# A change to a kernel

A Trainium2 kernel in raw Bass. Each change is traced through the code before it is run; then its result is given, and at the end why.

## The inputs

From the reference program:

~~~python
D_MODEL = 1024
BATCH = 1
SEQ = 256
DEPTH = 2
DEC_BATCH = 8
DEC_SEQ = 4
PAST_LEN = 1024
PAGE_SIZE = 128
C_CONV = 512
CONV_W = 31
N_HEADS = 8
N_KV = 2
HG = N_HEADS // N_KV
HEAD_DIM = 64
CMP_LEN = 32
CMP_STRIDE = 16
CMP_HID = 64
SLC_BLK = 64
N_SEL = 16
WINDOW = 512
ROPE_THETA = 10000.0
WIN_QBLK = 128
SLC_QBLK = 64
D_FF = ((-(-8 * D_MODEL // 3) + 255) // 256) * 256
ALPHA = (2.0 * DEPTH) ** 0.25
BETA = (8.0 * DEPTH) ** -0.25
LN_EPS = 1e-5
MASK_VALUE = -1e30
FORCE_SCORE = 1e4
KV_W = N_KV * HEAD_DIM
SPLIT_SIZES = (C_CONV, C_CONV, N_HEADS * HEAD_DIM, KV_W, KV_W, KV_W, KV_W, KV_W, KV_W, 3 * N_HEADS, D_MODEL, D_MODEL)
D_IN = sum(SPLIT_SIZES)
SCALE = HEAD_DIM ** -0.5
kernel_name = 'hybrid_conformer_nsa_decode_step'
~~~

The reference program's inputs, by name, type and shape:

~~~text
x_prompt: float32 [1, 256, 1024]
x_sample: float32 [8, 4, 1024]
cache_cmp_k: float32 [2, 80, 128, 2, 64]
cache_cmp_v: float32 [2, 80, 128, 2, 64]
cache_slc_k: float32 [2, 80, 128, 2, 64]
cache_slc_v: float32 [2, 80, 128, 2, 64]
state_win_k: float32 [2, 8, 512, 2, 64]
state_win_v: float32 [2, 8, 512, 2, 64]
state_conv: float32 [2, 8, 30, 512]
page_table: int32 [8, 8]
w_in: float32 [2, 1024, 4376]
cmp_pe_k: float32 [2, 32, 64]
cmp_w1_k: float32 [2, 32, 64, 64]
cmp_w2_k: float32 [2, 64, 64]
cmp_pe_v: float32 [2, 32, 64]
cmp_w1_v: float32 [2, 32, 64, 64]
cmp_w2_v: float32 [2, 64, 64]
conv_w: float32 [2, 31, 512]
conv_b: float32 [2, 512]
conv_ln_g: float32 [2, 512]
conv_ln_b: float32 [2, 512]
w_conv_out: float32 [2, 512, 1024]
w_attn_out: float32 [2, 512, 1024]
w_o: float32 [2, 1024, 1024]
ln1_g: float32 [2, 1024]
ln1_b: float32 [2, 1024]
w_gate: float32 [2, 1024, 2816]
w_up: float32 [2, 1024, 2816]
w_down: float32 [2, 2816, 1024]
ln2_g: float32 [2, 1024]
ln2_b: float32 [2, 1024]
~~~

## The kernel

This version passes the check below. Parts that the changes do not touch are left out, as marked.

~~~python
from contextlib import ExitStack
import numpy as np
import concourse.bass as bass
from concourse import mybir
F32 = mybir.dt.float32
F32R = mybir.dt.float32r
I32 = mybir.dt.int32
ALU = mybir.AluOpType
ACT = mybir.ActivationFunctionType
AX = mybir.AxisListType.X
P = 128
DEPTH, D_MODEL, SEQ, DEC_B, DEC_T = 2, 1024, 256, 8, 4
TOK = SEQ + DEC_B * DEC_T
NEW = DEC_B * DEC_T
PAST, PAGE, POOL = 1024, 128, 80
C_CONV, CONV_W = 512, 31
N_HEADS, N_KV, HD = 8, 2, 64
HG = N_HEADS // N_KV
CMP_LEN, STRIDE, SLC_BLK, WINDOW = 32, 16, 64, 512
D_FF = 2816
ALPHA = (2.0 * DEPTH) ** 0.25
EPS = 1e-5
# ... lines 23 to 25 left out
KD = D_MODEL // P
KC = C_CONV // P
KF = D_FF // P
# ... lines 29 to 33 left out
CH_IN = 8 + 6 + 4 + 16
CH_MIX = KD
CH_WO = KD
CH_GU = 2 * KF
CH_DOWN = KF
CHUNKS = CH_IN + CH_MIX + CH_WO + CH_GU + CH_DOWN
O_MIX = CH_IN
O_WO = O_MIX + 2 * KD
O_GU = O_WO + KD
O_DOWN = O_GU + 2 * KF
OUTS = O_DOWN + KD
SLOTS = 3
PAIRS = 3
AHEAD = SLOTS + PAIRS
EARLY = 18
FIRST_GU = CH_IN + CH_MIX + CH_WO
# ... lines 50 to 106 left out
def decoder_kernel(nc, xT, consts, page_table, weights, small, w1, w2, cmp_pages, slc_pages, win, past_u,
                   yT, kv_out, p_conv_out, s_conv_out, win_out):
    with ExitStack() as ctx:
        def tile(name, *free):
            return ctx.enter_context(nc.sbuf_tensor(name, [P] + list(free), F32))
        class Signal:
            def __init__(self, name, per_layer, unit=1, ahead=True):
                self.ahead = ahead
                self.sem, self.per_layer, self.unit, self.name = ctx.enter_context(nc.semaphore(name)), per_layer, unit, name
                self.count = 0
            def __call__(self, layer, k):
                assert (-self.per_layer if self.ahead else 0) < k <= self.per_layer, (self.name, k)
                return self.sem, layer * (self.per_layer * self.unit) + (self.per_layer * self.ahead + k) * self.unit
            def up(self, instruction):
                self.count += 1
                instruction.then_inc(self.sem, self.unit)
                return self.count
            def begin(self, eng):
                eng.sem_inc(self.sem, self.per_layer * self.unit)
            def end(self):
                assert self.count == self.per_layer, (self.name, self.count, self.per_layer)
        x_hi = ctx.enter_context(nc.sbuf_tensor("x_hi", [P, KD, TOK], F32R))
        x_lo = ctx.enter_context(nc.sbuf_tensor("x_lo", [P, KD, TOK], F32R))
        res = tile("res", KD * TOK)
        sq = tile("sq", KD * TOK)
# ... lines 132 to 135 left out
        conv = hid[:, 2 * KD * TOK:2 * KD * TOK + KC * TOK].rearrange("p (k t) -> p k t", k=KC)
        hid_hi = nc.alloc_sbuf_tensor_at("hid_hi", [P, KF, TOK], F32R, offset=hid_at)
        resv = res[:, :].rearrange("p (k t) -> p k t", k=KD)
        sqv = sq[:, :].rearrange("p (k t) -> p k t", k=KD)
# ... lines 140 to 146 left out
        nsa_hi = ctx.enter_context(nc.sbuf_tensor("nsa_hi", [P, KD, 24], F32R))
# ... lines 148 to 151 left out
        sig_u = tile("sig_u", 2, TOK)
# ... lines 153 to 166 left out
        xc = sq[:, 576:1088].rearrange("p (a s n) -> p a s n", a=2, s=8)
        h1 = res[:, 0:1040].rearrange("p (s c g b n) -> p s c g b n", s=2, c=2, g=2, b=2)
        hg = res[:, 1040:2064].rearrange("p (s c g b n) -> p s c g b n", s=2, c=2, g=2, b=2)
        hs = sq[:, 1152:1664].rearrange("p (c g b n) -> p c g b n", c=2, g=2, b=2)
        gel = sq[:, 1664:2176].rearrange("p (c g b n) -> p c g b n", c=2, g=2, b=2)
        h_bias = tile("h_bias", 2)
        gates_f = res[:, 0:TOK]
        gates = tile("gates", 3, 24)
# ... lines 175 to 185 stand in the diff
        w2_sb = tile("w2_sb", 2, 64)
        wch = tile("wch", SLOTS, 8, P)
        w_hi = ctx.enter_context(nc.sbuf_tensor("w_hi", [P, PAIRS, 8, P], F32R))
        w_lo = ctx.enter_context(nc.sbuf_tensor("w_lo", [P, PAIRS, 8, P], F32R))
        tap_s = res[:, KD * TOK - KC * NEW:].rearrange("p (c b t) -> p c b t", c=KC, b=DEC_B)
        hid_lo = nc.alloc_sbuf_tensor_at("hid_lo", [P, KF, TOK], F32R, offset=nc.sbuf_base + 4 * 2 * PAGES * 2 * P)
# ... lines 192 to 194 left out
        bank = [ctx.enter_context(nc.psum_tensor("proj%d" % i, [P, 512], F32)) for i in range(2)]
        ps_s = ctx.enter_context(nc.psum_tensor("ps_s", [P, 2, 512], F32))
        ps_w = ctx.enter_context(nc.psum_tensor("ps_w", [P, 512], F32))
        ps_t = ctx.enter_context(nc.psum_tensor("ps_t", [P, 2, 512], F32))
        ps_o = ctx.enter_context(nc.psum_tensor("ps_o", [P, 512], F32))
# ... lines 200 to 206 stand in the diff
            return sm[:, SMALL[name]]
        conv_w = s("conv_w").rearrange("p (c w) -> p c w", c=KC)
        nsa = s("nsa").rearrange("p (c w) -> p c w", c=KD)
        w1_sb = gate_b.rearrange("p k t -> p (k t)")[:, 0:2 * KD * P].rearrange("p (a c w) -> p a c w", a=2, c=KD)
# ... lines 211 to 213 left out
        chunk_in = [Signal("chunk_in%d" % i, slot_loads(i, CHUNKS, SLOTS), 16) for i in range(SLOTS)]
# ... lines 215 to 221 left out
        out_done = Signal("out_done", OUTS)
        down_used = Signal("down_used", CH_DOWN - sum((8 * m + 8) % KF == 0 for m in range(CH_DOWN)))
        gates_done = Signal("gates_done", 1)
        gates_turned = Signal("gates_turned", 1)
        turned = Signal("turned", 6)
        gout_turned = Signal("gout_turned", 2)
        v_turned = Signal("v_turned", 2)
# ... lines 229 to 235 stand in the diff
        gsum_done = Signal("gsum_done", 2)
        gt_done = Signal("gt_done", 2)
        gpv_done = Signal("gpv_done", 2)
        us_done = Signal("us_done", 8)
        ut_done = Signal("ut_done", 8)
        upv_done = Signal("upv_done", 8)
        out_read = [Signal("out_read%d" % i, OUTS // 2) for i in range(2)]
        ACT_ORDER, DVE_ORDER, POOL_ORDER = 256, 512, 64
        act_order = Signal("act_order", ACT_ORDER)
        gates_act = Signal("gates_act", 1)
        conv_hi_ready = Signal("conv_hi_ready", 1)
        attn_hi_ready = Signal("attn_hi_ready", 2)
        hid_hi_ready = Signal("hid_hi_ready", KF)
        gates_read = Signal("gates_read", 1)
        xc_ready = Signal("xc_ready", 1)
        hi_ready = Signal("hi_ready", CHUNKS)
        bias_half = Signal("bias_half", 1)
        x_hi_ready = Signal("x_hi_ready", 3 * KD)
        v_ready = Signal("v_ready", 2)
        h1_ready = Signal("h1_ready", 5)
# ... lines 256 to 262 stand in the diff
        gwin_ready = Signal("gwin_ready", 2)
        gexp2 = Signal("gexp2", 2)
        gpt_act = Signal("gpt_act", 2)
        uexp = Signal("uexp", 8)
        upt_ready = Signal("upt_ready", 8)
        ax_ready = Signal("ax_ready", 2)
        x_ready = Signal("x_ready", 2 * KD)
        ffn_tanh = Signal("ffn_tanh", KF)
        dve_order = Signal("dve_order", DVE_ORDER)
        conv_ready = Signal("conv_ready", 1)
        roped = Signal("roped", 6)
        qs_ready = Signal("qs_ready", 1)
# ... lines 275 to 282 stand in the diff
        x_sum = Signal("x_sum", 1)
        hid_lo_ready = Signal("hid_lo_ready", KF)
        conv_lo_ready = Signal("conv_lo_ready", 1)
        attn_lo_ready = Signal("attn_lo_ready", 2)
        pool_order = Signal("pool_order", POOL_ORDER)
        lo_ready = Signal("lo_ready", CHUNKS)
        conv_s_ready = Signal("conv_s_ready", 1)
        conv_act = Signal("conv_act", 1)
# ... lines 291 to 471 left out
                def do(i):
                    pool.wait_ge(*pool_order(layer, pool_order.up(i)))
# ... lines 474 to 488 left out
        def _(pe):
# ... lines 490 to 495 left out
            def start_out(layer, o):
                assert o == state["out"]
                state["out"] += 1
                pe.wait_ge(*out_read[o % 2](layer, o // 2))
                return bank[o % 2][:, 0:TOK]
            def project_x(layer, o, j, first):
                ps = start_out(layer, o)
                pe.wait_ge(*lo_ready(layer, j + 1))
                hi, lo = w_hi[:, j % PAIRS], w_lo[:, j % PAIRS]
                for kb in range(KD):
                    if first is not None:
                        pe.wait_ge(*x_lo_ready(layer, first + kb + 1))
                    mm(ps, hi[:, kb], x_hi[:, kb], start=kb == 0, stop=False)
                    mm(ps, lo[:, kb], x_hi[:, kb], start=False, stop=False)
                    last = mm(ps, hi[:, kb], x_lo[:, kb], start=False, stop=kb == KD - 1)
                out_done.up(last)
            def down(layer, n):
                ps = start_out(layer, O_DOWN + n)
                for kb in range(KF):
                    if n == 0:
                        pe.wait_ge(*hid_lo_ready(layer, kb + 1))
                    blk = n * KF + kb
                    j = CHUNKS - CH_DOWN + blk // 8
                    if blk % 8 == 0 or kb == 0:
                        pe.wait_ge(*lo_ready(layer, j + 1))
                    hi, lo = w_hi[:, j % PAIRS, blk % 8], w_lo[:, j % PAIRS, blk % 8]
                    mm(ps, hi, hid_hi[:, kb], start=kb == 0, stop=False)
                    mm(ps, lo, hid_hi[:, kb], start=False, stop=False)
                    last = mm(ps, hi, hid_lo[:, kb], start=False, stop=kb == KF - 1)
                    if blk % 8 == 7 and kb < KF - 1:
                        down_used.up(last)
                out_done.up(last)
            def branch_out(layer, n):
                src_hi, src_lo = (conv_hi, conv_lo) if n < KD else (attn_hi, attn_lo)
                ps = start_out(layer, O_MIX + n)
                j = CH_IN + n // 2
                pe.wait_ge(*lo_ready(layer, j + 1))
                for kb in range(4):
                    if n == KD and kb in (0, 3):
                        pe.wait_ge(*attn_lo_ready(layer, 1 + kb // 3))
                    hi, lo = w_hi[:, j % PAIRS, 4 * (n % 2) + kb], w_lo[:, j % PAIRS, 4 * (n % 2) + kb]
                    mm(ps, hi, src_hi[:, kb], start=kb == 0, stop=False)
                    mm(ps, lo, src_hi[:, kb], start=False, stop=False)
                    last = mm(ps, hi, src_lo[:, kb], start=False, stop=kb == 3)
                out_done.up(last)
            def fill(layer):
                o = state["out"]
                if o < CH_IN:
                    project_x(layer, o, o, None)
                else:
# ... lines 546 to 557 stand in the diff
                    pe.wait_ge(*hs_ready(layer, 4))
                    for c in range(2):
                        for sp_ in range(8):
                            last = mm(ps_w[:, 32 * c:32 * c + 32], w1_sb[:, c, sp_], xc[:, c, sp_], start=sp_ == 0, stop=sp_ == 7)
                else:
# ... lines 563 to 567 left out
                    else:
                        pe.wait_ge(*hs_ready(layer, i - 1))
                    ps = (ps_t[:, 0], ps_w)[i % 2]
                    for c in range(2):
                        for sp_ in range(8):
                            moving = pg[:, slot, :, c * P + sp_ * 16:c * P + sp_ * 16 + 16]
                            last = mm(ps[:, 256 * c:256 * c + 256], w1_sb[:, c, sp_], moving, start=sp_ == 0, stop=sp_ == 7)
                h_done.up(last)
            def second(layer, i):
                pe.wait_ge(*hg_ready(layer, i + 1))
                pe.wait_ge(*cmp_ready(layer, i))
                g = hg[0:64, i % 2]
                pe.wait_ge(*gates_read(layer, 1))
                pe.sem_inc(carrier_pe, 1)
                if i == 4:
# ... lines 583 to 586 left out
                    last = mm(ps_o[0:32, 64:128], hv[:, 0:32], w2_sb[0:64, 1], start=True, stop=True)
                else:
                    for gg in range(2):
                        mm(ps_o[64 * gg:64 * gg + 64, 0:P], w2_sb[0:64, 0], g[:, 0, gg], start=True, stop=True)
                    for b in range(2):
                        for gg in range(2):
                            last = mm(ps_o[0:64, P + (2 * b + gg) * 64:P + (2 * b + gg) * 64 + 64], g[:, 1, gg, b],
# ... lines 594 to 638 left out
            def group_scores(layer, gr):
# ... lines 640 to 660 left out
                for b in range(4):
                    last = mm(ps_w[32 * b:32 * b + 32, :], qs_rot[:, 4 * gr + b], wn[:, b, 0:WINDOW], start=True, stop=True)
# ... lines 663 to 675 left out
            def group_values(layer, gr):
# ... lines 677 to 680 left out
                for i in range(13):
                    for b in range(4):
                        slot, first = pages_of(gr, b)
# ... lines 684 to 689 left out
                        last = mm(ps_o[32 * b:32 * b + 32, 0:P], sq[:, i * P + 32 * b:i * P + 32 * b + 32], v, start=i == 0, stop=i == 12)
                gpv_done.up(last)
            def group_turn(layer, gr):
                pe.wait_ge(*gcopy_ready(layer, gr + 1))
# ... lines 694 to 701 stand in the diff
                    dst = ps_o[0:24, 0:TOK]
                    mm(dst, nsa_hi[:, kb], x_hi[:, kb], start=kb == 0, stop=False)
                    mm(dst, nsa_lo[:, kb], x_hi[:, kb], start=False, stop=False)
                    last = mm(dst, nsa_hi[:, kb], x_lo[:, kb], start=False, stop=kb == KD - 1)
                gates_done.up(last)
# ... lines 707 to 709 left out
                pe.wait_ge(*gates_act(layer, 1))
                for t, end in enumerate((P, 2 * P, TOK)):
                    last = pe.transpose(ps_s[:, 0, 24 * t:24 * t + 24], gates_f[0:24, end - P:end], k("ident")[0:24, 0:24])
# ... lines 713 to 715 left out
                for c in range(2):
                    for sp_ in range(8):
                        last = mm(ps_g[:, 2 * c:2 * c + 2], w1_sb[:, c, sp_], pe_emb[c][:, sp_], start=sp_ == 0, stop=sp_ == 7)
# ... lines 719 to 724 left out
                for i in range(6):
                    if i == 0:
                        pe.wait_ge(*out_read[0](layer, 9))
                        pe.wait_ge(*out_read[1](layer, 9))
                    if i == 2:
                        pe.wait_ge(*bias_ready(layer, 1))
                    if i >= 3:
                        pe.wait_ge(*roped(layer, i - 2))
                    src = k_raw[:, i] if i < 2 else q_raw[:, i - 2]
                    turned.up(mm(turn_ps[i][:, 0:TOK], k("turn"), src, start=True, stop=True))
                pe.wait_ge(*roped(layer, 4))
                for br, src in enumerate((VSL, VWI)):
                    for t in range(HALF):
                        last = pe.transpose(ps_s[:, 0, (2 * br + t) * P:(2 * br + t) * P + P], kv[:, src, t * P:t * P + P], k("ident"))
                v_turned.up(last)
                pe.wait_ge(*roped(layer, 5))
                pe.transpose(ps_s[0:32, 1, 0:P], kv[:, VWI, SEQ:TOK], k("ident"))
                v_turned.up(pe.transpose(ps_s[0:32, 1, P:2 * P], kv[:, VSL, SEQ:TOK], k("ident")))
                compress(layer, 3)
                second(layer, 2)
                fill(layer)
                second(layer, 3)
                compress(layer, 4)
# ... lines 748 to 757 stand in the diff
                spread_done.up(last)
                pe.wait_ge(*qs_ready(layer, 1))
                steps = {"g": (group_scores, group_transpose, group_values), "u": (unit_scores, unit_transpose, unit_values)}
                group_scores(layer, 0)
                for at, (kind, n) in enumerate(JOBS):
# ... lines 763 to 774 left out
                        steps[next_kind][0](layer, m)
                    for _f in range(fills[2]):
                        fill(layer)
# ... lines 778 to 804 stand in the diff
            act.wait_ge(x_in, 16)
            now = {}
            for c in range(KD):
                nc.scalar.activation(x_hi[:, c], resv[:, c], ACT.Copy).then_inc(first_hi, 1)
            def high_part(layer, n):
                user, back = before(n, CHUNKS, PAIRS)
                act.wait_ge(*chunk_in[n % SLOTS](layer, n // SLOTS + 1))
                signal, count = last_use(user)
                act.wait_ge(*signal(layer, count - back * signal.per_layer))
                hi_ready.up(nc.scalar.activation(w_hi[:, n % PAIRS].rearrange("p k n -> p (k n)"),
                                                 wch[:, n % SLOTS].rearrange("p k n -> p (k n)"), ACT.Copy))
            def do(out, in_, func, sig=None, wait=True, **kw):
                i = nc.scalar.activation(out, in_, func, **kw)
                sig = sig or act_order
                n = sig.up(i)
                if wait:
                    act.wait_ge(*sig(now["layer"], n))
            def read_out(o, out, func, wait=False, **kw):
                act.wait_ge(*out_done(now["layer"], o + 1))
                i = nc.scalar.activation(out, bank[o % 2][:, 0:TOK], func, **kw)
                i.then_inc(out_read[o % 2].sem, 1)
            def h1_copy(layer, i):
                act.wait_ge(*h_done(layer, i + 1))
                act.wait_ge(*hs_ready(layer, i - 1))
# ... lines 829 to 831 left out
                ps = (ps_t[:, 0], ps_w)[i % 2]
                for g in range(2):
# ... lines 834 to 836 left out
                    for c in range(2):
                        do(dst[:, c], src[:, c], ACT.Copy, h1_ready if g and c else None, wait=g and c)
            def gelu_act(layer, i):
# ... lines 840 to 842 left out
                act.wait_ge(*hs_ready(layer, i + 1))
                do(gf, hsf, ACT.Square, hsq_ready)
                act.wait_ge(*hin_ready(layer, i + 1))
                do(gf, gf, ACT.Tanh, hth_ready, scale=GELU_C)
            def second_out(layer, i):
                act.wait_ge(*w2_done(layer, i + 1))
                if i == 4:
                    act.wait_ge(*us_done(layer, 0))
                    act.wait_ge(*upv_done(layer, 0))
                    for g in range(2):
                        do(kp_cmp[64 * g:64 * g + 64, 16 * g:16 * g + 16], ps_o[64 * g:64 * g + 64, 0:16], ACT.Copy, scale=0.5, wait=False)
                    do(vp_cmp[0:32].rearrange("p (g d) -> p g d", g=2)[:, 0], ps_o[0:32, 64:128], ACT.Copy,
                       scale=k("own_kv")[0:32, 0:1])
                    do(vp_cmp[0:32].rearrange("p (g d) -> p g d", g=2)[:, 1], ps_o[0:32, 64:128], ACT.Copy,
                       scale=k("own_kv")[0:32, 1:2])
                    do(vp_cmp[0:32], vp_cmp[0:32], ACT.Copy, cmp_ready, scale=0.5)
                    return
                b = 2 * i
                do(k_cmp[:, b:b + 2], ps_o[:, 0:P].rearrange("p (b n) -> p b n", b=2), ACT.Copy, scale=0.5, wait=False)
# ... lines 862 to 875 stand in the diff
                base = (u % 2) * 1056
                pr = res[:, base:base + 1024].rearrange("p (a n) -> p a n", a=4)
                pc = res[:, base + 1024:base + 1056].rearrange("p (a n) -> p a n", a=2)
                if part == 0:
                    act.wait_ge(*uneg(layer, u + 1))
                    for a in range(6):
                        v = pr[:, a, 0:n] if a < 4 else pc[:, a - 4]
                        do(v, v, ACT.Exp, uexp if a == 5 else None, wait=False, bias=top[:, a:a + 1], accum_out=total[:, a:a + 1])
# ... lines 884 to 893 left out
            def group_act(layer, gr, part):
# ... lines 895 to 900 left out
                elif part == 1:
                    act.wait_ge(*gneg2(layer, gr + 1))
                    v = res[:, C_NS:C_END]
                    do(v, v, ACT.Exp, wait=False, bias=top[:, 1:2], accum_out=total[:, 1:2])
# ... lines 905 to 915 left out
            with layers(act) as layer:
# ... lines 917 to 949 left out
                act.wait_ge(*bias_ready(layer, 1))
# ... lines 951 to 953 left out
                act.wait_ge(*out_read[0](layer, 5))
                act.wait_ge(*out_read[1](layer, 5))
                for c in range(2):
                    for g in range(2):
                        for par in range(2):
                            src = kv[64 * g:64 * g + 64, KCR + c, 0:SEQ].rearrange("p (n s q) -> p q s n", q=2, s=8)[:, par]
                            last = c and g and par
                            do(xc[64 * par:64 * par + 64, c, :, 16 * g:16 * g + 16], src, ACT.Copy, xc_ready if last else None, wait=False)
# ... lines 962 to 964 left out
                do(v_tok[:].rearrange("p a b n -> p (a b n)"), ps_s[:, 0], ACT.Copy, v_ready, wait=False)
# ... lines 966 to 970 left out
                act.wait_ge(*roped(layer, 2))
# ... lines 972 to 976 left out
                fill_out()
                second_out(layer, 3)
                h1_copy(layer, 4)
# ... lines 980 to 990 stand in the diff
                    do(conv[:, c], conv[:, c], ACT.Identity, scale=half_gb[:, c:c + 1], bias=half_gb[:, KC + c:KC + c + 1], wait=c == KC - 1)
                do(sq[:, 0:KC * TOK], conv.rearrange("p k t -> p (k t)"), ACT.Tanh, swish_ready)
                def window_out(gr):
# ... lines 994 to 999 left out
                act.wait_ge(*conv_act(layer, 1))
                do(conv_hi[:].rearrange("p k t -> p (k t)"), sq[:, 0:KC * TOK], ACT.Copy, conv_hi_ready)
                for at, (kind, n) in enumerate(JOBS):
# ... lines 1003 to 1022 left out
                    if (kind, n) in (("u", 5), ("u", 7)):
                        blocks = slice(0, 3) if n == 5 else slice(3, 4)
                        act.wait_ge(*uo_ready(layer, n + 1))
                        do(attn_hi[:, blocks], attn[:, blocks], ACT.Copy, attn_hi_ready, wait=False)
                for which in range(2):
                    if which == 0:
                        act.wait_ge(*x_sum(layer, 1))
                        do(res[:], res[:], ACT.Copy, ax_ready, scale=ALPHA)
                        for c in range(KD):
                            act.wait_ge(*mixed_ready(layer, c + 1))
# ... lines 1033 to 1040 stand in the diff
                            if i >= 2:
                                act.wait_ge(*out_read[0](layer, O_GU // 2 + i - 1))
                            do(act_t[:, i % 2], bank[0][:, 0:TOK], ACT.Tanh, ffn_tanh, wait=False, scale=0.5)
                            high_part(layer, FIRST_GU + 2 * i + PAIRS)
                            high_part(layer, FIRST_GU + 2 * i + PAIRS + 1)
                            act.wait_ge(*out_read[1](layer, O_GU // 2 + i + 1))
                            do(hid_hi[:, i], act_g[:, i % 2], ACT.Copy, hid_hi_ready, wait=False)
# ... lines 1048 to 1070 stand in the diff
            for sig in owned:
                sig.end()
# ... lines 1073 to 1079 stand in the diff
            for c in range(KD):
                dve.wait_ge(first_hi, c + 1)
                v.tensor_tensor(x_lo[:, c], resv[:, c], x_hi[:, c].bitcast(F32), ALU.subtract).then_inc(first_lo, 1)
            dve.wait_ge(zeroed, 1)
            now = {}
            def do(i, sig=None, wait=True):
                sig = sig or dve_order
                n = sig.up(i)
                if wait:
                    dve.wait_ge(*sig(now["layer"], n))
            def read_out(o, i, wait=True):
                i.then_inc(out_read[o % 2].sem, 1)
                if wait:
                    dve.wait_ge(*out_read[o % 2](now["layer"], o // 2 + 1))
            def convolve(n):
                for _ in range(n):
                    c, tap = next(now["taps"])
                    out, in_ = conv[:, c, 0:SEQ], u_p[:, c, tap:tap + SEQ]
                    if tap:
                        dve.wait_ge(*dve_order(now["layer"], now["tap_at"][c]))
# ... lines 1100 to 1107 left out
            def compress_dve(layer, i, fill=0):
# ... lines 1109 to 1121 left out
                else:
                    ps = (ps_t[:, 0], ps_w)[i % 2]
# ... lines 1124 to 1135 left out
                dve.wait_ge(*hsq_ready(layer, i + 1))
                do(v.tensor_scalar(gf, gf, 0.044715, 1.0, ALU.mult, ALU.add))
                do(v.tensor_tensor(gf, gf, hsf, ALU.mult), hin_ready)
                convolve(fill - fill // 2)
                dve.wait_ge(*hth_ready(layer, i + 1))
                dve.wait_ge(*w2_done(layer, i - 1))
                if i == 4:
                    for c in range(2):
                        at = 256 * c
                        do(v.scalar_tensor_tensor(out=hgf[:, at:at + 32], in0=gf[:, 32 * c:32 * c + 32], scalar=1.0,
# ... lines 1146 to 1164 stand in the diff
                base = (u % 2) * 1056
                pr = res[:, base:base + 1024].rearrange("p (a n) -> p a n", a=4)
                pc = res[:, base + 1024:base + 1056].rearrange("p (a n) -> p a n", a=2)
                dve.wait_ge(*us_done(layer, u + 1))
# ... lines 1169 to 1174 left out
                do(v.scalar_tensor_tensor(out=pr[:, :, 0:n], in0=src, scalar=SCALE, in1=mask, op0=ALU.mult, op1=ALU.add), wait=False)
# ... lines 1176 to 1260 left out
            with layers(dve) as layer:
# ... lines 1262 to 1288 left out
                dve.wait_ge(*gates_read(layer, 1))
# ... lines 1290 to 1293 left out
                dve.wait_ge(*bias_half(layer, 1))
# ... lines 1295 to 1299 left out
                for i in range(6):
# ... lines 1301 to 1305 left out
                    do(v.tensor_tensor(dst, dst, rope_t, ALU.add), roped)
# ... lines 1307 to 1309 left out
                for gg in range(2):
                    rows = slice(64 * gg, 64 * gg + 64)
                    for src, dst in ((q_raw, qs_raw), (q_rot, qs_rot)):
                        for hh in range(HG):
# ... lines 1314 to 1321 stand in the diff
                for gr in range(2):
                    do(v.tensor_reduce(gates_s[:, gr], gate_t[:, gr].rearrange("p h n -> p n h"), AX, ALU.add))
                outs = iter(range(18, O_MIX + KD))
                def merge(n):
                    gate = (gate_a[:, n] if n < KD else gate_b[:, n - KD])
                    o = O_MIX + n
                    dve.wait_ge(*out_done(layer, o + 1))
# ... lines 1329 to 1334 left out
                def low_attention(i, blocks):
                    dve.wait_ge(*attn_hi_ready(layer, i + 1))
# ... lines 1337 to 1370 left out
                def low_features(c, n, source):
                    dve.wait_ge(*x_hi_ready(layer, n + 1))
                    do(v.tensor_tensor(x_lo[:, c], source[:, c], x_hi[:, c].bitcast(F32), ALU.subtract), x_lo_ready, wait=False)
                for n in range(KD):
                    merge(KD + n)
                    do(v.tensor_tensor(gate_a[:, n], gate_a[:, n], gate_b[:, n], ALU.add), mixed_ready, wait=False)
# ... lines 1377 to 1379 left out
                def low_hidden(i):
                    dve.wait_ge(*hid_hi_ready(layer, i + 1))
                    do(v.tensor_tensor(hid_lo[:, i], act_g[:, i % 2], hid_hi[:, i].bitcast(F32), ALU.subtract), hid_lo_ready)
                for which in range(2):
                    if which == 1:
                        for i in range(KF):
                            o = O_GU + 2 * i
                            dve.wait_ge(*ffn_tanh(layer, i + 1))
                            read_out(o, v.scalar_tensor_tensor(out=act_g[:, i % 2], in0=act_t[:, i % 2], scalar=1.0, in1=bank[0][:, 0:TOK],
                                                               op0=ALU.add, op1=ALU.mult))
                            dve.wait_ge(*out_done(layer, o + 2))
                            read_out(o + 1, v.tensor_tensor(act_g[:, i % 2], act_g[:, i % 2], bank[1][:, 0:TOK], ALU.mult))
# ... lines 1392 to 1408 stand in the diff
            for sig in owned:
                sig.end()
def _arrange(a):
# ... lines 1412 to 1417 left out
    for l in range(DEPTH):
# ... lines 1419 to 1433 left out
        def cols(v):
# ... lines 1435 to 1483 left out
~~~

## The check

Each version is built for the chip and then run in the instruction-level simulator with its race detector on. The run must end, and the outputs must be finite and agree with the reference within bounds. A version can fail by a data race, a semaphore race, a deadlock, NaN or inf, wrong values, a read of memory that it has not written, or a refusal by the build. The simulator fills memory that was never written with NaN and refuses most reads of bytes that still belong to an earlier tile.

## Change 1, to the kernel above

~~~diff
--- before.py
+++ after.py
@@ -175,11 +175,13 @@
         gates_s = tile("gates_s", 2, 3)
         half_gb = tile("half_gb", 2 * KC)
         rstd = sig_u[:, 1]
+        sums = sig_u[:, 0]
         act_t, act_g = q_raw[:, 0:2], q_raw[:, 2:4]
         top = tile("top", 8)
         imp = tile("imp", 2, 16)
         drop = tile("drop", 16)
         eps = tile("eps", 1)
+        warm = tile("warm", 1)
         cst = tile("cst", N_CONST)
         vp_cmp = cst[:, CONST["spread"]][:, 0:P]
         sm = tile("sm", N_SMALL)
@@ -200,7 +202,8 @@
         ps_m = ps_t[:, 0, :]
         ps_g = ps_t[:, 1, :]
         turn_ps = [ps_s[:, 0, :], ps_s[:, 1, :], ps_g] * 2
-        stat_ps = [a[:, 0:TOK] for a in (ps_g, ps_m, ps_s[:, 0], ps_s[:, 1], ps_s[:, 0], ps_s[:, 1])]
+        conv_mean, conv_var = ps_g[:, 0:TOK], ps_m[:, 0:TOK]
+        seed_ps, mean_ps, square_ps = ps_g[:, 0:TOK], ps_s[:, 0, 0:TOK], ps_s[:, 1, 0:TOK]
         def k(name):
             return cst[:, CONST[name]]
         def s(name):
@@ -229,7 +232,7 @@
         bias_done = Signal("bias_done", 1)
         h_done = Signal("h_done", 5)
         w2_done = Signal("w2_done", 5)
-        stat_done = Signal("stat_done", 6)
+        stat_done = Signal("stat_done", 8)
         spread_done = Signal("spread_done", 1)
         gm_done = Signal("gm_done", 2)
         gs_done = Signal("gs_done", 2)
@@ -256,7 +259,8 @@
         hsq_ready = Signal("hsq_ready", 5)
         hth_ready = Signal("hth_ready", 5)
         cmp_ready = Signal("cmp_ready", 5)
-        squared = Signal("squared", 10)
+        squared = Signal("squared", 2 + 2 * KD)
+        mean_squared = Signal("mean_squared", 2)
         sd_ready = Signal("sd_ready", 3)
         swish_ready = Signal("swish_ready", 1)
         gexp1 = Signal("gexp1", 2)
@@ -275,8 +279,11 @@
         hs_ready = Signal("hs_ready", 5)
         hin_ready = Signal("hin_ready", 5)
         hg_ready = Signal("hg_ready", 5)
-        centered = Signal("centered", 10)
-        normed = Signal("normed", 10)
+        centered = Signal("centered", 2)
+        normed = Signal("normed", 2 + 2 * 5)
+        seed_ready = Signal("seed_ready", 2)
+        var_ready = Signal("var_ready", 2)
+        partial_ready = Signal("partial_ready", 4)
         nsa_ready = Signal("nsa_ready", 1)
         bias_ready = Signal("bias_ready", 1)
         x_lo_ready = Signal("x_lo_ready", 3 * KD)
@@ -546,12 +553,40 @@
                     if o == O_MIX:
                         pe.wait_ge(*conv_lo_ready(layer, 1))
                     branch_out(layer, o - O_MIX)
-            def statistics(layer, n, source, mean, ready):
-                ps = stat_ps[stat_done.count]
-                for kb in range(n):
+            def conv_statistics(layer, source, ps, ready):
+                for kb in range(KC):
                     ready(kb)
-                    last = mm(ps, mean, source[:, kb], start=kb == 0, stop=kb == n - 1)
+                    last = mm(ps, k("mean_c"), source[:, kb], start=kb == 0, stop=kb == KC - 1)
                 stat_done.up(last)
+            def features_summed(layer, which, kb):
+                o = (O_WO, O_DOWN)[which] + kb
+                return out_read[o % 2](layer, o // 2 + 1)
+            def seed_mean(layer, which):
+                pe.wait_ge(*features_summed(layer, which, 0))
+                stat_done.up(mm(seed_ps, k("mean_d"), resv[:, 0], start=True, stop=True))
+            def features_statistics(layer, which):
+                pe.wait_ge(*partial_ready(layer, 2 * which + 1))
+                mm(mean_ps, k("mean_d"), sums, start=True, stop=False)
+                pe.wait_ge(*partial_ready(layer, 2 * which + 2))
+                mm(square_ps, k("mean_d"), sqv[:, 0], start=True, stop=False)
+                pe.wait_ge(*features_summed(layer, which, KD - 1))
+                stat_done.up(mm(mean_ps, k("mean_d"), resv[:, KD - 1], start=False, stop=True))
+                pe.wait_ge(*squared(layer, 2 + KD * which + KD))
+                stat_done.up(mm(square_ps, k("mean_d"), sqv[:, KD - 1], start=False, stop=True))
+            def project_two(layer, o, j, first):
+                ps = [start_out(layer, o), start_out(layer, o + 1)]
+                for i in range(2):
+                    pe.wait_ge(*lo_ready(layer, j + i + 1))
+                for kb in range(KD):
+                    pe.wait_ge(*x_lo_ready(layer, first + kb + 1))
+                    last = []
+                    for i in range(2):
+                        hi, lo = w_hi[:, (j + i) % PAIRS], w_lo[:, (j + i) % PAIRS]
+                        mm(ps[i], hi[:, kb], x_hi[:, kb], start=kb == 0, stop=False)
+                        mm(ps[i], lo[:, kb], x_hi[:, kb], start=False, stop=False)
+                        last.append(mm(ps[i], hi[:, kb], x_lo[:, kb], start=False, stop=kb == KD - 1))
+                for i in range(2):
+                    out_done.up(last[i])
             def compress(layer, i):
                 if i == 4:
                     pe.wait_ge(*xc_ready(layer, 1))
@@ -694,8 +729,9 @@
                 gout_turned.up(pe.transpose(ps_o[:, P:2 * P], group_rows, k("ident")))
             with layers(pe) as layer:
                 state["out"] = 0
-                for o in range(8):
-                    project_x(layer, o, o, -KD if o == 0 else None)
+                project_two(layer, 0, 0, -KD)
+                for o in range(2, 8):
+                    project_x(layer, o, o, None)
                 pe.wait_ge(*nsa_ready(layer, 1))
                 pe.wait_ge(*uo_ready(layer, 0))
                 for kb in range(KD):
@@ -748,10 +784,10 @@
                 pe.wait_ge(*conv_ready(layer, 1))
                 pe.wait_ge(*conv_s_ready(layer, 1))
                 pe.wait_ge(*roped(layer, 6))
-                statistics(layer, KC, conv, k("mean_c"), lambda kb: None)
+                conv_statistics(layer, conv, conv_mean, lambda kb: None)
                 second(layer, 4)
                 fill(layer)
-                statistics(layer, KC, sqv, k("mean_c"), lambda kb: pe.wait_ge(*squared(layer, kb // 2 + 1)))
+                conv_statistics(layer, sqv, conv_var, lambda kb: pe.wait_ge(*squared(layer, kb // 2 + 1)))
                 pe.wait_ge(*centered(layer, 2))
                 for gr in range(2):
                     last = mm(ps_g[:, 24 * gr:24 * gr + 24], k("spread")[P - NEW:, gr * P:gr * P + P], gates[P - NEW:, 2], start=True, stop=True)
@@ -778,27 +814,25 @@
                     steps[kind][2](layer, n)
                 for n in range(KD):
                     branch_out(layer, KD + n)
-                for which in range(2):
-                    if which == 0:
-                        for n in range(KD):
-                            project_x(layer, O_WO + n, CH_IN + CH_MIX + n, 0 if n == 0 else None)
-                        first = O_WO
-                    else:
-                        for n in range(2 * KF):
-                            project_x(layer, O_GU + n, CH_IN + CH_MIX + CH_WO + n, KD if n == 0 else None)
-                        for n in range(KD):
-                            down(layer, n)
-                        first = O_DOWN
-                    def summed(kb):
-                        pe.wait_ge(*out_read[(first + kb) % 2](layer, (first + kb) // 2 + 1))
-                    statistics(layer, KD, resv, k("mean_d"), summed)
-                    statistics(layer, KD, sqv, k("mean_d"), lambda kb: pe.wait_ge(*squared(layer, 3 + 4 * which + kb // 2)))
+                project_two(layer, O_WO, CH_IN + CH_MIX, 0)
+                seed_mean(layer, 0)
+                for n in range(2, KD):
+                    project_x(layer, O_WO + n, CH_IN + CH_MIX + n, None)
+                features_statistics(layer, 0)
+                project_two(layer, O_GU, FIRST_GU, KD)
+                for n in range(2, 2 * KF):
+                    project_x(layer, O_GU + n, FIRST_GU + n, None)
+                for n in range(KD):
+                    down(layer, n)
+                    if n == 1:
+                        seed_mean(layer, 1)
+                features_statistics(layer, 1)
             for sig in (out_done, down_used, gates_turned, gout_turned, gates_done, turned, v_turned, bias_done, h_done, w2_done, stat_done, spread_done, gm_done, gs_done,
                         gsum_done, gt_done, gpv_done, us_done, ut_done, upv_done):
                 sig.end()
         @block.scalar
         def _(act):
-            owned = (act_order, conv_hi_ready, attn_hi_ready, hid_hi_ready, gates_act, hi_ready, bias_half, x_hi_ready, gates_read, xc_ready, v_ready, h1_ready, hsq_ready, hth_ready, cmp_ready, squared, sd_ready,
+            owned = (act_order, conv_hi_ready, attn_hi_ready, hid_hi_ready, gates_act, hi_ready, bias_half, x_hi_ready, gates_read, xc_ready, v_ready, h1_ready, hsq_ready, hth_ready, cmp_ready, squared, mean_squared, sd_ready,
                      swish_ready, gexp1, gwin_ready, gexp2, gpt_act, uexp, upt_ready, ax_ready, x_ready, ffn_tanh)
             for sig in owned + (out_read[0], out_read[1], kv_stored, conv_stored, win_stored):
                 sig.begin(act)
@@ -862,14 +896,27 @@
                 v = ps_o[0:64, P:3 * P].rearrange("p (b n) -> p b n", b=2)
                 do(v_misc[32:64, b:b + 2], v[0:32], ACT.Copy, scale=0.5, wait=False)
                 do(v_misc[64:95, b:b + 2], v[32:63], ACT.Copy, cmp_ready, scale=0.5)
-            def norm_sd_squares(layer, which, source, n):
-                for part in range(n // 2):
+            def conv_squares(layer):
+                for part in range(2):
                     cols = slice(2 * part * TOK, 2 * (part + 1) * TOK)
-                    act.wait_ge(*centered(layer, (4 * which - 2 if which else 0) + part + 1))
-                    do(sq[:, cols], source[:, cols], ACT.Square, squared, wait=False)
-            def norm_sd_root(layer, which):
-                act.wait_ge(*stat_done(layer, 2 * which + 2))
-                do(rstd, stat_ps[2 * which + 1], ACT.Sqrt, sd_ready, bias=eps[:, 0:1])
+                    act.wait_ge(*centered(layer, part + 1))
+                    do(sq[:, cols], conv.rearrange("p k t -> p (k t)")[:, cols], ACT.Square, squared, wait=False)
+            def features_square(layer, which, n):
+                if n:
+                    o = (O_WO, O_DOWN)[which] + n
+                    act.wait_ge(*out_read[o % 2](layer, o // 2 + 1))
+                else:
+                    act.wait_ge(*seed_ready(layer, which + 1))
+                do(sqv[:, n], resv[:, n], ACT.Square, squared, wait=False)
+            def features_mean_square(layer, which):
+                act.wait_ge(*stat_done(layer, 3 * which + 4))
+                do(sqv[:, 1], mean_ps, ACT.Square, mean_squared, wait=False)
+                do(warm[:], eps[:, 0:1], ACT.Sqrt, wait=False)
+                act.wait_ge(*var_ready(layer, which + 1))
+                do(rstd, rstd, ACT.Sqrt, sd_ready)
+            def conv_root(layer):
+                act.wait_ge(*stat_done(layer, 2))
+                do(rstd, conv_var, ACT.Sqrt, sd_ready, bias=eps[:, 0:1])
             def unit_act(layer, u, part):
                 t = u % HALF
                 n = P * (t + 1)
@@ -980,11 +1027,11 @@
                 gelu_act(layer, 4)
                 act.dma_start(p_conv_out[bass.ds(layer, 1)].rearrange("a p c t -> p (a c) t"), u_p[:, :, SEQ:SEQ + TAIL]).then_inc(conv_stored.sem, 16)
                 act.dma_start(s_conv_out[bass.ds(layer, 1)].rearrange("a p c b t -> p (a c) b t"), u_s[:]).then_inc(conv_stored.sem, 16)
-                norm_sd_squares(layer, 0, conv.rearrange("p k t -> p (k t)"), KC)
+                conv_squares(layer)
                 act.wait_ge(const_in, 16)
                 second_out(layer, 4)
                 fill_out()
-                norm_sd_root(layer, 0)
+                conv_root(layer)
                 group_act(layer, 0, 0)
                 act.wait_ge(*normed(layer, 2))
                 for c in range(KC):
@@ -1033,8 +1080,10 @@
                             do(x_hi[:, c], gate_a[:, c], ACT.Copy, x_hi_ready, wait=False)
                             if c % 2:
                                 high_part(layer, CH_IN + (KD + c) // 2 + PAIRS)
-                        for n in range(CH_IN + CH_MIX + PAIRS, CH_IN + CH_MIX + CH_WO + PAIRS):
-                            high_part(layer, n)
+                        for n in range(KD - 1):
+                            high_part(layer, CH_IN + CH_MIX + PAIRS + n)
+                            features_square(layer, 0, n)
+                        features_square(layer, 0, KD - 1)
                     else:
                         for i in range(KF):
                             act.wait_ge(*out_done(layer, O_GU + 2 * i + 1))
@@ -1048,23 +1097,29 @@
                             if i == 2:
                                 act.wait_ge(*x_lo_ready(layer, 2 * KD))
                                 do(res[:], res[:], ACT.Copy, ax_ready, scale=ALPHA)
-                        for n in range(CHUNKS - CH_DOWN + PAIRS, CHUNKS):
-                            high_part(layer, n)
-                        high_part(layer + 1, 0)
-                    norm_sd_squares(layer, 1 + which, res[:], KD)
-                    if which == 1:
-                        high_part(layer + 1, 1)
-                    norm_sd_root(layer, 1 + which)
+                        n = 0
+                        for c in range(CH_DOWN - 1):
+                            if n < KD - 1 and 8 * c + 7 >= KF * (n + 1) + 4:
+                                features_square(layer, 1, n)
+                                n += 1
+                            j = CHUNKS - CH_DOWN + PAIRS + c
+                            high_part(*((layer, j) if j < CHUNKS else (layer + 1, j - CHUNKS)))
+                        assert n == KD - 1
+                        features_square(layer, 1, KD - 1)
+                    features_mean_square(layer, which)
+                    if which == 0:
+                        high_part(layer, FIRST_GU + PAIRS - 1)
                     gn, bn = (s("g1"), s("b1")) if which == 0 else (s("g2"), s("b2"))
                     for c in range(KD):
-                        if c % 2 == 0:
-                            act.wait_ge(*normed(layer, 3 + 4 * which + c // 2))
+                        if c < 2 or c % 2 == 0:
+                            act.wait_ge(*normed(layer, 2 + 5 * which + (c + 1 if c < 2 else 2 + c // 2)))
                         do(resv[:, c], resv[:, c], ACT.Identity, x_ready, scale=gn[:, c:c + 1], bias=bn[:, c:c + 1], wait=False)
                         if c:
                             act.wait_ge(*x_ready(layer, KD * which + c))
                             do(x_hi[:, c - 1], resv[:, c - 1], ACT.Copy, x_hi_ready, wait=False)
                     act.wait_ge(*x_ready(layer, KD * which + KD))
                     do(x_hi[:, KD - 1], resv[:, KD - 1], ACT.Copy, x_hi_ready, wait=True)
+                    do(warm[:], eps[:, 0:1], ACT.Tanh, wait=False)
                 high_part(layer + 1, 2)
                 act.sem_inc(act_order.sem, ACT_ORDER - act_order.count)
                 act_order.count = ACT_ORDER
@@ -1073,7 +1128,7 @@
         @block.vector
         def _(dve):
             v = nc.vector
-            owned = (dve_order, conv_lo_ready, attn_lo_ready, hid_lo_ready, nsa_ready, bias_ready, x_lo_ready, x_sum, conv_ready, roped, qs_ready, hs_ready, hin_ready, hg_ready, centered, normed, conv_act,
+            owned = (dve_order, conv_lo_ready, attn_lo_ready, hid_lo_ready, nsa_ready, bias_ready, x_lo_ready, x_sum, conv_ready, roped, qs_ready, hs_ready, hin_ready, hg_ready, var_ready, seed_ready, partial_ready, centered, normed, conv_act,
                      spread_read, gneg1, gimp, gneg2, gp_ready, gpt_dve, gcopy_ready, go_ready, us_read, uneg, up_ready, uo_ready, mixed_ready)
             for sig in owned:
                 sig.begin(dve)
@@ -1146,19 +1201,72 @@
                                                   in1=hsf[:, 32 * c:32 * c + 32], op0=ALU.add, op1=ALU.mult), hg_ready if c else None)
                 else:
                     do(v.scalar_tensor_tensor(out=hgf, in0=gf, scalar=1.0, in1=hsf, op0=ALU.add, op1=ALU.mult), hg_ready)
-            def center(layer, which, source, n):
-                dve.wait_ge(*stat_done(layer, 2 * which + 1))
-                ps = stat_ps[2 * which]
-                for part in range(n // 2):
-                    two = source[:, 2 * part:2 * part + 2]
-                    do(v.tensor_tensor(two, two, ps.unsqueeze(1).broadcast_to([P, 2, TOK]), ALU.subtract), centered, wait=False)
-                dve.wait_ge(*centered(layer, centered.count))
-            def normalise(layer, which, source, n):
-                dve.wait_ge(*sd_ready(layer, which + 1))
+            def conv_center(layer):
+                dve.wait_ge(*stat_done(layer, 1))
+                for part in range(2):
+                    two = conv[:, 2 * part:2 * part + 2]
+                    do(v.tensor_tensor(two, two, conv_mean.unsqueeze(1).broadcast_to([P, 2, TOK]), ALU.subtract), centered, wait=False)
+                dve.wait_ge(*centered(layer, 2))
+            def conv_normalise(layer):
+                dve.wait_ge(*sd_ready(layer, 1))
                 do(v.reciprocal(rstd, rstd))
-                for part in range(n // 2):
-                    two = source[:, 2 * part:2 * part + 2]
+                for part in range(2):
+                    two = conv[:, 2 * part:2 * part + 2]
                     do(v.tensor_tensor(two, two, rstd.unsqueeze(1).broadcast_to([P, 2, TOK]), ALU.mult), normed, wait=False)
+            def features_norm(layer, which, low):
+                first = (O_WO, O_DOWN)[which]
+                def add_out(n, wait=True):
+                    o = first + n
+                    dve.wait_ge(*out_done(layer, o + 1))
+                    read_out(o, v.scalar_tensor_tensor(out=resv[:, n], in0=bank[o % 2][:, 0:TOK], scalar=0.5, in1=resv[:, n],
+                                                       op0=ALU.mult, op1=ALU.add), wait=wait)
+                def shift(n):
+                    do(v.scalar_tensor_tensor(out=resv[:, n], in0=seed_ps, scalar=-float(KD), in1=resv[:, n], op0=ALU.mult, op1=ALU.add),
+                       None if n else seed_ready)
+                def add_square(n):
+                    dve.wait_ge(*squared(layer, 2 + KD * which + n + 1))
+                    do(v.tensor_tensor(sqv[:, 0], sqv[:, 0], sqv[:, n], ALU.add), partial_ready if n == KD - 2 else None)
+                dve.wait_ge(*ax_ready(layer, which + 1))
+                add_out(0)
+                dve.wait_ge(*stat_done(layer, 3 * which + 3))
+                shift(0)
+                shift(1)
+                for n in range(1, KD - 1):
+                    add_out(n)
+                    do(v.tensor_tensor(sums, resv[:, 0] if n == 1 else sums, resv[:, n], ALU.add), partial_ready if n == KD - 2 else None)
+                    shift(n + 1)
+                    if n > 1:
+                        add_square(n - 1)
+                add_square(KD - 2)
+                add_out(KD - 1, wait=False)
+                def subtract(c):
+                    two = resv[:, c:c + 2]
+                    do(v.tensor_tensor(two, two, mean_ps.unsqueeze(1).broadcast_to([P, 2, TOK]), ALU.subtract))
+                def scale(c, n):
+                    some = resv[:, c:c + n]
+                    do(v.tensor_tensor(some, some, rstd.unsqueeze(1).broadcast_to([P, n, TOK]), ALU.mult), normed, wait=False)
+                dve.wait_ge(*stat_done(layer, 3 * which + 4))
+                subtract(0)
+                dve.wait_ge(*mean_squared(layer, which + 1))
+                dve.wait_ge(*stat_done(layer, 3 * which + 5))
+                do(v.scalar_tensor_tensor(out=rstd, in0=square_ps, scalar=EPS, in1=sqv[:, 1], op0=ALU.add, op1=ALU.subtract), var_ready)
+                subtract(2)
+                dve.wait_ge(*sd_ready(layer, which + 2))
+                do(v.reciprocal(rstd, rstd))
+                scale(0, 1)
+                scale(1, 1)
+                low(0)
+                scale(2, 2)
+                low(1)
+                subtract(4)
+                low(2)
+                scale(4, 2)
+                low(3)
+                subtract(6)
+                low(4)
+                scale(6, 2)
+                for c in range(5, KD):
+                    low(c)
             def unit_first(layer, u):
                 t = u % HALF
                 n = P * (t + 1)
@@ -1314,8 +1422,8 @@
                             i = v.tensor_copy(dst[rows, :, gg, hh], src[rows, hh, SEQ:TOK].rearrange("p (b t) -> p b t", b=DEC_B))
                             do(i, qs_ready if gg and dst is qs_rot and hh == HG - 1 else None, wait=False)
                 compress_dve(layer, 4)
-                center(layer, 0, conv, KC)
-                normalise(layer, 0, conv, KC)
+                conv_center(layer)
+                conv_normalise(layer)
                 dve.wait_ge(*spread_done(layer, 1))
                 do(v.tensor_tensor(gate_t[:], ps_g[:, 0:48].rearrange("p (a h n) -> p a h n", a=2, n=3),
                                    k("head").unsqueeze(1).unsqueeze(3).broadcast_to([P, 2, 8, 3]), ALU.mult), spread_read)
@@ -1392,17 +1500,7 @@
                             if i:
                                 low_hidden(i - 1)
                         low_hidden(KF - 1)
-                    first = O_WO if which == 0 else O_DOWN
-                    dve.wait_ge(*ax_ready(layer, which + 1))
-                    for n in range(KD):
-                        o = first + n
-                        dve.wait_ge(*out_done(layer, o + 1))
-                        read_out(o, v.scalar_tensor_tensor(out=resv[:, n], in0=bank[o % 2][:, 0:TOK], scalar=0.5, in1=resv[:, n],
-                                                           op0=ALU.mult, op1=ALU.add), wait=False)
-                    center(layer, 1 + which, resv, KD)
-                    normalise(layer, 1 + which, resv, KD)
-                    for c in range(KD):
-                        low_features(c, KD * (which + 1) + c, resv)
+                    features_norm(layer, which, lambda c: low_features(c, KD * (which + 1) + c, resv))
                     dve.wait_ge(*x_lo_ready(layer, KD * (which + 2)))
                 dve.sem_inc(dve_order.sem, DVE_ORDER - dve_order.count)
                 dve_order.count = DVE_ORDER
~~~

### Trace

1. Hunks in order.
 - Tiles: `sums = sig_u[:, 0]` is an alias, and `warm` adds one float per partition.
 - PSUM names: conv uses `ps_g`/`ps_m`. Features use `ps_g` (seed), `ps_s[:,0]` (mean) and `ps_s[:,1]` (square).
 - Signals: `stat_done` 8, `squared` 18, `centered` 2, `normed` 12. New are `mean_squared`, `seed_ready`, `var_ready`, `partial_ready`.
 - PE: `conv_statistics`, `seed_mean`, `features_statistics`, `project_two` on both `bank`s, and the layer body.
 - ACT: `features_square`, `features_mean_square`, `conv_root`, interleaved `high_part`, warm activations.
 - DVE: `features_norm` replaces add, center, normalise and low.

2. Signal totals.
 - `stat_done`: 2 conv + 3 + 3 = 8. Indices are 3,4,5 and 6,7,8, matching `3*which+3/4/5`.
 - `squared`: 2+8+8 = 18.
 - `normed`: 2 + 5 + 5. ACT asks for 1,2,3,4,5 at c = 0,1,2,4,6, which matches `scale(0,1)`, `(1,1)`, `(2,2)`, `(4,2)`, `(6,2)`.
 - `partial_ready`: two per norm, `sums` at n=6 first, then `add_square(6)`. PE waits 2w+1 before `sums` and 2w+2 before `sqv[:,0]`.
 - `seed_ready`, `var_ready` and `mean_squared` reach 2 each. All are in `owned` lists, so `begin` and `end` cover them.

3. Arithmetic. `mean_d` over block 0 gives sum/1024. `shift` subtracts 8 times that, the block mean, equal on every partition, from each block once: 0 and 1 before the loop, then n+1 = 2..7. `sums` holds blocks 0..6 and block 7 enters by its own matmul. `sqv[:,0]` accumulates squares 1..6 onto square 0, and block 7 is again separate. Variance is E[x²] + EPS − mean², after a shift that keeps the mean small. Is any block squared before its shift? `shift(n)` precedes `add_out(n)`, and ACT waits for `out_read` of n; for n=0 it waits `seed_ready`. Correct values throughout.

4. PE interleaving. `project_two` opens groups in bank 0 and bank 1. O_WO=50 and O_GU=58 are even, so the pair never shares a bank. `first_mm` clears only its own bank. The same holds for `mean_ps` and `square_ps`. `start_out(58)` and `start_out(59)` ask `out_read` 29 each, supplied by outputs 56 and 57. x_lo waits are −7..0, 1..8 and 9..16, all legal.

5. Deadlock, first norm. ACT runs `high_part(45+n)`, then square n. Chunk 45 needs chunk 42 consumed, given by output 50. Square 0 needs the seed, which PE issues right after `project_two`; that needs only chunks 42 and 43. DVE at n=2 waits square 1, and PE output n needs `add_out(n-2)`, so at most square n−4 is required. Chunks 50 and 51 are made at n=5 and 6, enough for the second `project_two`; chunk 52 follows the mean square. No cycle.

6. Deadlock, second norm. The condition `8c+7 >= 22(n+1)+4` fires at c = 3,6,8,11,14,17,19 for n = 0..6, so the assertion n==7 holds. At c=3 ACT waits for the seed, which follows `down(1)`: blocks to 43, down chunk 5, prepared at c=2. At c=13 the high part waits block 111, output 5, hence `add_out(3)`, hence square 1, done at c=6. At c=19, j=116 becomes chunk 0 of the next layer; its pair slot was last held by chunk 114, used inside output 7. At c=20 chunk 1 waits for output 7, requiring `add_out(5)` and square 3, issued at c=11. It closes.

7. Tail handshake. `low(0)` needs x_hi 0, which ACT writes after `normed` 2; both scales precede it. `low(1)` needs c=2, so `scale(2,2)`, issued before. `low(3)` needs c=4, so `scale(4,2)`, issued before. `low(5)` needs `scale(6,2)`. No cycle here either.

8. SBUF hazards.
 - Does `subtract(6)` overwrite block 7 under ACT's square? DVE has passed `stat_done` 5, whose matmul waited for the last `squared`.
 - Does ACT overwrite `sqv[:,1]` while `add_square(1)` reads? ACT waits `stat_done` 4, after `partial_ready` 2.
 - `sums` is rewritten only after PE's read is covered by `stat_done`.
 - `add_out(7, wait=False)` is covered by `features_summed(KD-1)` before stat 4.
 - `warm` is written by ACT alone, with a completion wait between writes (`sd_ready` and the last `x_hi` copy from the Sqrt to the Tanh, `ax_ready` ahead of the next Sqrt). `eps` was already the Sqrt bias.

9. PSUM hazards. Seed reads of `ps_g` finish before later writes. `mean_ps` is last read by `subtract(6)`, before the final `low` results that PE awaits. PE finishes `square_ps` in another bank while `mean_ps` is read. Are readers of `mean_ps` ordered? ACT does `act.wait_ge(*stat_done(layer, 3 * which + 4))` then Square of `mean_ps`. DVE waits the same count and runs `subtract(0)`, and only afterwards waits `mean_squared`. Both read bank `ps_s[:,0]` with nothing between. The Trainium skill's PSUM page says ScalarE and VectorE reads of one bank and quadrant collide on hardware. No write is involved, so no byte depends on their order; whether the simulator's detector reports a pair of reads is not shown.

10. Operands and budgets. `scalar_tensor_tensor` takes one PSUM tensor and one SBUF tensor each time, legal under the one-PSUM-input rule. `subtract` and `scale` likewise. `dve_order` grows by about 42 and `act_order` by 4; limits are 512 and 256, and the rest of the counts sit in lines left out. A space total cannot be formed; growth is tiny.

11. Weighing. Counts, values and progress all close. The one open exposure is the read-against-read on `ps_s[:,0]`, a real chip hazard that a detector looking for a conflicting write would not report; should it report bank sharing, the result is a data race. The riskiest new access otherwise, the mean square into `sqv[:,1]`, is closed by `stat_done` 4 behind `partial_ready` 2. The forecast is a pass, with B as the main alternative.

Verdict before the run: it passes the check (chance of passing: 68 in 100).

### Result

The version failed with a data race.

~~~text
PsumBankConflict: PSUM bank conflict (core 0): Activation READ(ps_s) and the earlier DVE READ(ps_s) both use PSUM bank 2, partitions 0-31, and nothing orders them: the earlier instruction is DVE instruction #452 and engine Activation is only synchronized with DVE instructions through #451.
Prior Instruction I-12452 : DVE TensorTensor wait:S[stat_done]>=R[DVE_tmp_11877] out=[dt.float32@res_set:[[2304, 128], [1, 576]]] in=[dt.float32@res_set:[[2304, 128], [1, 576]], dt.float32@ps_s_set:[[1024, 128], [0, 2], [1, 288]]] op=AluOpType.subtract  update:S[dve_order]++1
Current Instruction I-10046 : ACT Activation wait:S[stat_done]>=R[Activation_tmp_9777] out=[dt.float32@sq_set+288:[[2304, 128], [1, 288]]] in=[dt.float32@ps_s_set:[[1024, 128], [1, 288]], 0, 1, 0] func=ActivationFunctionType.Square  update:S[mean_squared]++1
~~~

## Trying a fix

Step 9 named this pair: DVE instruction #452 is `subtract(0)`, Activation's Square reads the same bank 2, and Activation is synchronized with DVE only through #451. A repair can order the reads; moving the existing `mean_squared` wait before `subtract(0)` also covers the later subtracts.

~~~diff
--- before.py
+++ after.py
@@ -1247,6 +1247,6 @@
                     do(v.tensor_tensor(some, some, rstd.unsqueeze(1).broadcast_to([P, n, TOK]), ALU.mult), normed, wait=False)
                 dve.wait_ge(*stat_done(layer, 3 * which + 4))
+                dve.wait_ge(*mean_squared(layer, which + 1))
                 subtract(0)
-                dve.wait_ge(*mean_squared(layer, which + 1))
                 dve.wait_ge(*stat_done(layer, 3 * which + 5))
                 do(v.scalar_tensor_tensor(out=rstd, in0=square_ps, scalar=EPS, in1=sqv[:, 1], op0=ALU.add, op1=ALU.subtract), var_ready)
~~~

The Square's completion raises `mean_squared`, so every `subtract` now reads `mean_ps` after it. The Square waits for `stat_done` alone, and neither it nor the preceding ACT work needs a subtract, so no cycle appears. Counts and space are unchanged. The printed reads of `seed_ps` and `square_ps` are DVE's only. The remaining risk is a later fault hidden by this one, such as a reuse of `sq` or `sig_u` in left-out lines, or the second norm's wider overlap. Chance of passing: 77 in 100.

The patched version passed the check.

The run confirms that ordering the Square before `subtract(0)` removes the reported conflict and that no later fault stops the check; the patched version was not run on a chip. The patch cures the fault: `mean_squared` rises when the Square completes. It gives up the overlap of `subtract(0)` with that Square. The `stat_done` wait left above it is now implied. The printed lines show no other place to mend.

## Why change 1 failed

The Trainium skill's PSUM page decides the case: ScalarE and VectorE must not access one bank and quadrant at the same time, two reads included.

In the passing kernel only `center` read the features' mean. ACT's root read `stat_ps[2 * which + 1]`, the other bank of `ps_s`, and waited for a later count of `stat_done`, whose matmuls followed `center` through `squared`.

A chip could be harmed (not run): the page reports `PSUM_COLLISION` for overlapping ScalarE and VectorE reads, mostly with wrong data. The two streams must overlap in time, which a shared release makes likely.

The trace in hindsight. Step 9 found the exact pair and the missing order, then dismissed it: "No write is involved, so no byte depends on their order". That contradicts the page it had just cited, which counts reads against reads as a collision and says that colliding readers mostly get wrong data.

Step 11 rightly called this "a real chip hazard" but forecast a pass by supposing a detector that looks only for a conflicting write, an assumption with nothing behind it. The patched version leaves the rest of the change as it was and passes.

Step 10 has a small slip: `scale` is not "likewise" a PSUM operation, because `rstd` and `resv` are both in SBUF; it is legal all the same. The totals of step 2, the values of c in step 6 and the 42 added `dve_order` increments of step 10 hold on a recount.

To carry over. When a change gives a PSUM bank and quadrant a second reader on another engine, at the same bytes or at others, check that a completion wait orders the two readers; a shared wait on the producing matmul releases both together, and two reads of one bank and quadrant already conflict.
